# A change to a kernel

A Trainium2 kernel in raw Bass. Each change is traced through the code before it is run; then its result is given, and at the end why.

## The inputs

From the reference program:

~~~python
D_MODEL = 1024
BATCH = 1
SEQ = 1024
DEPTH = 1
DEC_BATCH = 8
DEC_SEQ = 8
PAST_LEN = 4096
PAGE_SIZE = 128
D_MIX = D_MODEL
D_ATTN = D_MIX // 2
D_CONV = D_MIX - D_ATTN
HEAD_DIM = 64
N_HEADS = D_ATTN // HEAD_DIM
N_IDX_HEADS = 8
IDX_DIM = 32
TOPK_MAX = 256
CONV_WIDTH = 3
D_FF = 4 * D_MODEL
N_BUCKETS = 32
MAX_DISTANCE = 128
Q_BLOCK = 128
EPS = 1e-6
ATTN_SCALE = HEAD_DIM ** -0.5
INDEX_SCALE = (IDX_DIM ** -0.5) * (N_IDX_HEADS ** -0.5)
SPLITS = (D_ATTN, D_ATTN, D_ATTN,
          N_IDX_HEADS * IDX_DIM, IDX_DIM,
          N_IDX_HEADS,
          D_CONV, D_CONV, D_CONV)
D_IN = sum(SPLITS)
kernel_name = "hymba_dsa_shortconv_decode_step"
_drawn_inputs = setup_inputs
def setup_inputs(seed: int = 0) -> dict:
    key = jax.random.key(seed)
    ks = jax.random.split(key, 20)
    n_pages = PAST_LEN // PAGE_SIZE
    in_use = DEC_BATCH * n_pages
    n_phys = in_use + max(1, in_use // 4)
    f32 = jnp.float32
    nrm = lambda k, shape, s=1.0: (jax.random.normal(k, shape, f32) * s)
    page_table = jax.random.permutation(ks[0], n_phys)[:in_use].reshape(DEC_BATCH, n_pages).astype(jnp.int32)
    return {
        "x_prompt": nrm(ks[1], (BATCH, SEQ, D_MODEL)),
        "x_sample": nrm(ks[2], (DEC_BATCH, DEC_SEQ, D_MODEL)),
        "cache_k": nrm(ks[3], (DEPTH, n_phys, PAGE_SIZE, N_HEADS, HEAD_DIM)),
        "cache_v": nrm(ks[4], (DEPTH, n_phys, PAGE_SIZE, N_HEADS, HEAD_DIM)),
        "cache_kidx": nrm(ks[5], (DEPTH, n_phys, PAGE_SIZE, IDX_DIM)),
        "state_conv": nrm(ks[6], (DEPTH, DEC_BATCH, CONV_WIDTH - 1, D_CONV)),
        "page_table": page_table,
        "rel_bias": nrm(ks[7], (N_BUCKETS, N_HEADS), 0.5),
        "g_mix": 1.0 + nrm(ks[8], (DEPTH, D_MODEL), 0.01),
        "w_in": nrm(ks[9], (DEPTH, D_MODEL, D_IN), D_MODEL ** -0.5),
        "conv_w": nrm(ks[10], (DEPTH, CONV_WIDTH, D_CONV), CONV_WIDTH ** -0.5),
        "w_out": nrm(ks[11], (DEPTH, D_MIX, D_MODEL), D_MIX ** -0.5),
        "g_mlp": 1.0 + nrm(ks[12], (DEPTH, D_MODEL), 0.01),
        "w_up": nrm(ks[13], (DEPTH, D_MODEL, D_FF), D_MODEL ** -0.5),
        "w_down": nrm(ks[14], (DEPTH, D_FF, D_MODEL), D_FF ** -0.5),
        "g_final": 1.0 + nrm(ks[15], (D_MODEL,), 0.01),
    }
def setup_inputs(seed=0):
    import zlib
    import numpy as np
    out = dict(_drawn_inputs(seed))
    spreads = {}
    factors = {}
    for name, (base, spread) in spreads.items():
        noise = np.random.default_rng([zlib.crc32(name.encode()), seed]).standard_normal(out[name].shape)
        drawn = base * np.exp(spread * noise) if base else spread * noise
        out[name] = __import__('jax').numpy.asarray(drawn.astype(out[name].dtype))
    for name, factor in factors.items():
        out[name] = (out[name] * factor).astype(out[name].dtype)
    return out
~~~

## The kernel

This version passes the check below. Parts that the changes do not touch are left out, as marked.

~~~python
from contextlib import ExitStack
import numpy as np
import concourse.bass as bass
from concourse import mybir
# ... lines 5 to 10 stand in the diff
U8 = mybir.dt.uint8
AX = mybir.AxisListType.X
ds = bass.ds
P = 128
D = 1024
KT = D // P
SEQ = 1024
NB = SEQ // P
DB, DS = 8, 8
SMP = DB * DS
TOK = SEQ + SMP
PAST, PAGE = 4096, 128
NPG = PAST // PAGE
NPAIR = NPG // 2
H, HD = 8, 64
IH, ID = 8, 32
DA = H * HD
# ... lines 28 to 36 left out
TILES = [(t * P, min(P, TOK - t * P)) for t in range((TOK + P - 1) // P)]
NT = len(TILES)
CH = [(0, 384), (384, 384), (768, TOK - 768)]
CW = 384
# ... lines 41 to 47 left out
SEGW = [(i + 1) * P for i in range(FIRST, NB)]
NEWC = 2 * NPG * P // 4
SEGW.append(NEWC + SMP)
NSEG = len(SEGW)
SEGO = [sum(SEGW[:s]) for s in range(NSEG)]
SMPSEG = NSEG - 1
SCW = sum(SEGW)
# ... lines 55 to 60 stand in the diff
    import math
    r = np.arange(P)
    c = np.zeros((P, KW), np.float32)
# ... lines 64 to 73 left out
    seld = np.zeros((P, DB, P), np.uint16)
# ... lines 75 to 77 left out
    own_head = ((q[:, None] // DS) == (np.arange(DA)[None, :] // HD)) * one
# ... lines 79 to 97 left out
    col = np.arange(NEWC)
# ... lines 99 to 111 left out
UNITS = []
# ... lines 113 to 149 left out
STEP_TURN = {H * (i + 1) + 2: i for i in range(NB)}
def build(nc, a, outs):
    ctx = ExitStack()
# ... lines 153 to 159 stand in the diff
        top = [0]
        def place(n, at=None):
# ... lines 162 to 168 stand in the diff
        xT = v3(xT_, a=KT)
        nT_, NTAT = place(KT * TOK)
        nT = v3(nT_, a=KT)
        mixT_, MIXAT = place(KT * TOK)
        mixT = v3(mixT_, a=KT)
        const, _ = place(KW)
# ... lines 175 to 187 stand in the diff
        wis = v3(wis_, a=NT)
        bS_, _ = place(192)
        rbd, _ = place(8)
        rb31, _ = place(8)
        cnt2, _ = place(8)
        pgidx_, _ = place(2)
        pgidx = pgidx_.bitcast(I32)
        small, _ = place(64)
        eps = small[:, 0:1]
# ... lines 197 to 201 left out
        ptb_, _ = place(DB * NPG)
        ptb = ptb_.bitcast(I32)
# ... lines 204 to 209 stand in the diff
        ulast_, _ = place(4 * 18)
        ulast = v3(ulast_, a=4)
        kT_, KTAT = place(4 * (TOK + 64))
        kT = v3(kT_, a=4)
        V_, VAT = place(NT * DA)
        V = v3(V_, a=NT)
        QIAT = top[0]
        qiT_, _ = place(2 * TOK)
        qiT = v3(qiT_, a=2)
        kiT4, _ = place(TOK)
        krow_, KRAT = place(2 * 512)
        krow = v3(krow_, a=2)
        kirep_, _ = place(2 * P, KRAT + 512)
        kirep = v3(kirep_, a=2)
        W0 = top[0]
        slab, _ = place(2 * KT * 512)
        slab = slab.rearrange("p (s k c) -> p s k c", s=2, k=KT)
        uw = 2 + SEQ + DB * (2 + DS)
# ... lines 228 to 235 stand in the diff
        ohs, _ = place(3072, KTAT)
        RQ_, _ = place(512, KTAT + 3072)
        RQ = RQ_.rearrange("p (q h r) -> p q h r", q=DS, h=H)
        kx, _ = place(4096, MIXAT)
        kiTc_, _ = place(4096, MIXAT + 4096)
        kiTc = v3(kiTc_, a=32)
        QiBD_, _ = place(2048, KTAT)
        QiBD = QiBD_.rearrange("p (b k h q) -> p b k h q", b=DB, k=4, h=IH)
        WB_, _ = place(1024, KTAT + 2048)
        WB = v3(WB_, a=DB)
        SEL_, _ = place(1024, KTAT + 3072)
        SEL = v3(SEL_, a=DB)
        wcol, _ = place(8, KTAT + 4096)
        relu_ = krow_
        relu = v3(relu_, a=2)
# ... lines 251 to 263 stand in the diff
        prob = v3(pr_, a=2)
        pT_, _ = place(2048, W0 + 2048)
        probT = pT_.rearrange("p (s k q) -> p s k q", s=2, k=NB)
        mnear_, _ = place(2048, W0 + 4096)
        mnear = mnear_.rearrange("p (h c) -> p h c", h=H)
        nbias_, _ = place(2048, W0 + 6144)
        nbias = nbias_.rearrange("p (h c) -> p h c", h=H)
        arow, _ = place(512, KRAT)
        rings = [place(4096, NTAT + 4096 * k)[0].rearrange("p (s k d) -> p s k d", s=4, k=2) for k in range(2)]
        kring, vring = rings
        KTb_, _ = place(2048, W0 + 8192)
        KTb = KTb_.rearrange("p (s a k) -> p s a k", s=4, a=4)
# ... lines 276 to 300 stand in the diff
        rb_in, ohp_in, ohs_in, rows_turned = sem("rb_in"), sem("ohp_in"), sem("ohs_in"), sem("rows_turned")
        cols_ready, eps_set, x_turned, xt_dve = sem("cols_ready"), sem("eps_set"), sem("x_turned"), sem("xt_dve")
        xt_act, sq_ready, sq_used, root_ready = sem("xt_act"), sem("sq_ready"), sem("sq_used"), sem("root_ready")
        norm_ready, pj_ready, pj_act, pj_dve = sem("norm_ready"), sem("pj_ready"), sem("pj_act"), sem("pj_dve")
        kirep_ready, conv_done, v_ready, v_act = sem("kirep_ready"), sem("conv_done"), sem("v_ready"), sem("v_act")
        vst, kist, ust, dve_step = sem("vst"), sem("kist"), sem("ust"), sem("dve_step")
        act_step, wi_ready, wi_out, wi_in = sem("act_step"), sem("wi_ready"), sem("wi_out"), sem("wi_in")
        sel_in, ulast_ready, ulast_turned, urow_ready = sem("sel_in"), sem("ulast_ready"), sem("ulast_turned"), sem("urow_ready")
        ix_ready, ix_relu, ix_acc, causal_done = sem("ix_ready"), sem("ix_relu"), sem("ix_acc"), sem("causal_done")
        kx_in, kx_turned, kc_act, kc_dve = sem("kx_in"), sem("kx_turned"), sem("kc_act"), sem("kc_dve")
        wb_ready, qib_ready, si_ready, si_relu = sem("wb_ready"), sem("qib_ready"), sem("si_ready"), sem("si_relu")
        si_sum, sc_out, rank_in, sel_done = sem("si_sum"), sem("sc_out"), sem("rank_in"), sem("sel_done")
        rbd_ready, bt_ready = sem("rbd_ready"), sem("bt_ready")
        bt_sb, bt_out, nbias_in, bs_ready = sem("bt_sb"), sem("bt_out"), sem("nbias_in"), sem("bs_ready")
        bs_done, mnear_ready, lg_ready, lg_max = sem("bs_done"), sem("mnear_ready"), sem("lg_ready"), sem("lg_max")
        p_ready, pt_ready, pt_act, pt_dve = sem("p_ready"), sem("pt_ready"), sem("pt_act"), sem("pt_dve")
        pv_done, arow_ready, arow_turned, blk_done = sem("pv_done"), sem("arow_ready"), sem("arow_turned"), sem("blk_done")
        seld_in, pd_ready, pd_done, od_ready = sem("seld_in"), sem("pd_ready"), sem("pd_done"), sem("od_ready")
        rq_ready, mx_ready, kt_used = sem("rq_ready"), sem("mx_ready"), sem("kt_used")
        qb_ready, k_used, v_used, kt_ready = sem("qb_ready"), sem("k_used"), sem("v_used"), sem("kt_ready")
        kt_act, kt_dve, folded, l_done = sem("kt_act"), sem("kt_dve"), sem("folded"), sem("l_done")
        exp_done = sem("exp_done")
# ... lines 323 to 328 stand in the diff
        slab_in = [sem(f"slab_in{n}") for n in range(8)]
        kring_in = [sem(f"kring_in{s}") for s in range(4)]
        vring_in = [sem(f"vring_in{s}") for s in range(4)]
        kst = [sem("k_stored0"), sem("k_stored1")]
        yst = [sem("y_stored0"), sem("y_stored1")]
        block = ctx.enter_context(nc.Block())
        w_in_v = a["w_in"].rearrange("l (k p) c -> p (l k) c", p=P)
        w_up_v = a["w_up"].rearrange("l (k p) c -> p (l k) c", p=P)
        w_dn_v = a["w_down"].rearrange("l (f p) c -> p (l f) c", p=P)
# ... lines 338 to 359 left out
            ptc.append(tot)
            tot += 1 if n // H < 4 else 2
# ... lines 362 to 367 stand in the diff
                sp.dma_start(xrow[t][0:P, :], rows_of(xp, xs, t)).then_inc(x_in[t], 16)
            sp.dma_start(const, a["c_main"]).then_inc(const_in, 16)
# ... lines 370 to 375 left out
            for t in range(2, NT):
                sp.dma_start(xrow[t][0:TILES[t][1], :], rows_of(xp, xs, t)).then_inc(x_in[t], 16)
            sp.dma_start(ptb, a["page_table"].rearrange("b g -> (b g)").rearrange("(o n) -> o n", o=1)
                         .broadcast_to([P, DB * NPG])).then_inc(ptab_in, 16)
# ... lines 380 to 401 left out
            sp.dma_start(wscr, wis[0:SMP, NT - 1, :]).then_inc(wi_out, 16)
# ... lines 403 to 405 left out
            for k in range(2):
                for h in range(IH):
                    sp.dma_start(wcol[k * 64 + h * 8:k * 64 + h * 8 + 8, :],
                                 wscr[:, h].rearrange("(b q) -> q b", b=DB), allow_slow_non_contiguous=True).then_inc(wi_in, 16)
            sp.wait_ge(pj_ready, NFIRST)
            load_slab(2)
            sp.wait_ge(v_ready, NT)
            load_slab(3)
            sp.wait_ge(si_sum, 32)
            sp.dma_start(RANK, a["c_rank"]).then_inc(rank_in, 16)
# ... lines 416 to 421 left out
            sp.dma_start(own_head_u[0:SMP, :], a["c_bd"]).then_inc(seld_in, 16)
            sp.wait_ge(ust, 32)
            sp.dma_start(seld_u, a["c_seld"]).then_inc(seld_in, 16)
            sp.wait_ge(ptab_in, 48)
            def pages(i, src, ring, ring_in, used):
# ... lines 427 to 429 left out
                for s in range(4):
                    sp.wait_ge(used, i * 4 + s + 1)
                    for g in range(2):
                        sp.dma_start(ring[64 * g:64 * g + 64, s, :, :],
                                     src[ds(ids[2 * s + g], 1), :, :].rearrange("o r (k d) -> (o r) k d", k=2)).then_inc(ring_in[s], 16)
            with sp.Fori(0, VLAG // 2) as i:
                pages(i, ck, kring, kring_in, k_used)
            with sp.Fori(VLAG // 2, LGN // 2) as i:
                pages(i, ck, kring, kring_in, k_used)
                pages(i - VLAG // 2, cv, vring, vring_in, v_used)
            with sp.Fori(LGN // 2, NSTEP // 2) as i:
                pages(i - VLAG // 2, cv, vring, vring_in, v_used)
            sp.wait_ge(pv_done, LGN)
            sp.wait_ge(kt_used, NTILE)
            for t in range(NT):
# ... lines 445 to 455 stand in the diff
                sp.dma_start(rows_of(yp, ys, t), yrow[t % 2][0:TILES[t][1], :]).then_inc(yst[t % 2], 16)
            sp.wait_ge(yst[0], 16 * 5)
            sp.wait_ge(yst[1], 16 * 4)
        @block.gpsimd
        def _(pool):
# ... lines 461 to 464 left out
            pool.wait_ge(x_turned, 2 * NT)
            pool.indirect_dma_start(kx, None, cki, bass.IndirectOffsetOnAxis(ap=pgidx[:, 0:1], axis=0)).then_inc(kx_in, 16)
            pool.wait_ge(pj_act, UCNT[UPOS[("idx", NT - 1)]])
# ... lines 468 to 486 left out
            for i in range(NB):
                c0 = P if i == 0 else 0
                m = (const[:, K_CAUS + c0:K_CAUS + 2 * P] if i < FIRST
                     else seg[i - FIRST][:, (i - 1) * P:(i + 1) * P])
                for h in range(H):
# ... lines 492 to 497 stand in the diff
            pool.wait_ge(kst[1], 16 * 4)
# ... lines 499 to 515 stand in the diff
                               ACT.Copy).then_inc(xt_act, 1)
# ... lines 517 to 523 stand in the diff
                    return
                act.wait_ge(pj_ready, u + 1)
                b = bank(u % NPB)
                if kind == "idx":
                    w = TILES[x][1]
                    ins = act.activation(kiw[0:w, x, :], b[0:w, 0:NIDX], ACT.Copy)
                elif kind == "qi":
# ... lines 531 to 560 left out
            for n in range(NIX):
# ... lines 562 to 565 left out
                act.activation(v, v, ACT.Relu).then_inc(ix_relu, 1)
# ... lines 567 to 572 left out
            for half in range(2):
# ... lines 574 to 578 left out
                for n in range(16 * half, 16 * half + 16):
# ... lines 580 to 582 left out
                    act.activation(relu[:, n % 2, :], bank(4 + n % 2), ACT.Relu).then_inc(si_relu, 1)
# ... lines 584 to 620 left out
            act.wait_ge(l_done, QKN[-1])
            for t, (o, w) in enumerate(TILES):
# ... lines 623 to 642 stand in the diff
                    act.wait_ge(yst[t % 2], 16 * (t // 2))
# ... lines 644 to 658 stand in the diff
            for t, (o, w) in enumerate(TILES):
                pe.wait_ge(x_in[t], 16)
                for g in range(2):
                    if t >= 4:
                        pe.wait_ge((xt_dve, xt_act)[g], t - 3)
                    for k in range(4):
                        i = pe.transpose(bank((2 * t + g) % 8)[:, k * P:k * P + w], xrow[t][0:w, (4 * g + k) * P:(4 * g + k + 1) * P],
# ... lines 666 to 668 left out
            pe.wait_ge(xt_dve, NT)
            pe.wait_ge(xt_act, NT)
            pe.transpose(bank(7)[:, 0:NROWS], prow, ident[0:NROWS, 0:NROWS]).then_inc(rows_turned, 1)
# ... lines 672 to 676 left out
            for t in range(3):
                out = bank(6)[64 * t:64 * t + 64, 0:P] if t < 2 else bank(6)[0:64, P:P + SMP]
                for q in range(DS):
                    o = (t * DS + q) * P
# ... lines 681 to 687 stand in the diff
                if u >= NPB and not NFIRST <= u < NFIRST + NPB:
                    pe.wait_ge(pj_act if UNITS[u - NPB][2] == "act" else pj_dve, UCNT[u - NPB])
                if u == 0:
                    pe.wait_ge(norm_ready, 3)
                    pe.wait_ge(bt_sb, 1)
                if kind == "idx":
# ... lines 694 to 713 left out
                else:
                    j, c = x
                    o, w = CH[c]
                    if kind == "qi":
                        s, col = 0, j * P
                    elif kind == "q":
                        s, col = 1, j * P
                        if x == (0, 0):
                            pe.wait_ge(slab_in[3], 16)
                    else:
                        s, col = j % 2, P * ("cg", "h", "bg").index(kind)
# ... lines 725 to 732 left out
            pe.wait_ge(pj_dve, UCNT[UPOS[("kit", NT - 1)]])
# ... lines 734 to 758 left out
            pe.wait_ge(v_act, NT)
# ... lines 760 to 809 left out
            def k_logits(n, tt):
                m = 2 * n + tt
                b, c = m // NPAIR, tt * P
                bias = m % NPAIR == NPAIR - 1
# ... lines 814 to 936 left out
            for t, (o, w) in enumerate(TILES):
                pe.wait_ge(x2_in[t], 16)
                for g in range(2):
                    if t >= 4:
                        pe.wait_ge((x2_dve, x2_act)[g], t - 3)
                    for k in range(4):
                        i = pe.transpose(bank((2 * t + g) % 8)[:, k * P:k * P + w], xrow2[t][0:w, (4 * g + k) * P:(4 * g + k + 1) * P],
                                         ident[0:w, 0:w])
                    i.then_inc(x2_turned, 1)
            pe.wait_ge(x2_dve, NT)
# ... lines 947 to 988 stand in the diff
                    for k in range(4):
                        i = pe.transpose(bank((2 * t + g) % 8)[0:w, k * P:(k + 1) * P], nT[:, 4 * g + k, o:o + w], ident)
                    i.then_inc(y_turned, 1)
        @block.vector
        def _(dve):
            steps = [0, 0]
            def link(ins):
# ... lines 996 to 1010 stand in the diff
                dve.tensor_copy(xT[:, 0:4, o:o + w], bank((2 * t) % 8).rearrange("p (a b) -> p a b", a=4)[:, :, 0:w]).then_inc(xt_dve, 1)
            dve.wait_ge(rows_turned, 1)
            link(dve.tensor_copy(colsT, bank(7)[:, 0:NROWS]))
            dve.tensor_copy(mm[:, 0:1], colsT[:, 0:1]).then_inc(cols_ready, 1)
            dve.wait_ge(rb_in, 32)
            dve.tensor_tensor(rbd[0:NBUCK, :], rbd[0:NBUCK, :], rb31[0:NBUCK, :], ALU.subtract).then_inc(rbd_ready, 1)
# ... lines 1017 to 1021 left out
                i = dve.tensor_copy(RQ[0:NBUCK, q, :, q], rbd[0:NBUCK, :])
            i.then_inc(rq_ready, 1)
# ... lines 1024 to 1030 stand in the diff
                w = TILES[t][1]
                dve.wait_ge(pj_act, UCNT[UPOS[("idx", t)]])
                if t >= 2:
# ... lines 1034 to 1036 left out
            def unit(u):
                kind, x, e = UNITS[u]
# ... lines 1039 to 1042 left out
                if kind == "h":
# ... lines 1044 to 1046 left out
                    if c < 2:
                        uu = ubuf[:, 2 + o:2 + o + w]
                        dve.tensor_tensor(uu, b[:, 0:w], uu, ALU.mult).then_inc(pj_dve, 1)
# ... lines 1050 to 1053 left out
                    dve.tensor_tensor(us, b[:, pw:w].rearrange("p (b t) -> p b t", b=DB), us, ALU.mult).then_inc(pj_dve, 1)
# ... lines 1055 to 1061 left out
                    for j in range(3):
# ... lines 1063 to 1069 left out
                        else:
                            dve.scalar_tensor_tensor(out=yp_, in0=ubuf[:, 2:2 + SEQ], scalar=cw, in1=yp_, op0=ALU.mult, op1=ALU.add)
                            dve.scalar_tensor_tensor(out=ys_, in0=usm[:, :, 2:10], scalar=cw, in1=ys_, op0=ALU.mult, op1=ALU.add).then_inc(conv_done, 1)
                            dve.wait_ge(conv_done, ch + 1)
                else:
                    dst = mixT[:, 4 + ch, o:o + w]
                    dve.tensor_tensor(dst, b[:, 0:w], dst, ALU.mult).then_inc(pj_dve, 1)
# ... lines 1077 to 1091 left out
            dve.tensor_scalar(wis[:, 0:NB, :], kiw[:, 0:NB, ID:NIDX], SCALE_I, None, ALU.mult).then_inc(dve_step, 1)
            dve.tensor_scalar(wis[0:SMP, NB, :], kiw[0:SMP, NB, ID:NIDX], SCALE_I, None, ALU.mult).then_inc(wi_ready, 1)
# ... lines 1094 to 1097 left out
            for n in range(NIX):
# ... lines 1099 to 1104 left out
                if h == 0:
                    dve.tensor_scalar(dst, v, wis[0:r, blk, h:h + 1], None, ALU.mult).then_inc(ix_acc, 1)
                else:
                    dve.wait_ge(ix_acc, n)
                    dve.scalar_tensor_tensor(out=dst, in0=v, scalar=wis[0:r, blk, h:h + 1], in1=dst, op0=ALU.mult, op1=ALU.add).then_inc(ix_acc, 1)
# ... lines 1110 to 1122 left out
            dve.tensor_tensor(WB, SEL, wcol.rearrange("p (b o) -> p b o", o=1).broadcast_to([P, DB, P]), ALU.mult).then_inc(wb_ready, 1)
# ... lines 1124 to 1192 left out
            dve.tensor_scalar(TM[0:64, NEWC:NEWC + SMP], smp[0:64, NEWC:NEWC + SMP], -1.0, -NEG, ALU.add, ALU.mult).then_inc(sel_done, 1)
            for s in range(SMPSEG):
# ... lines 1195 to 1201 left out
                dve.tensor_scalar(seg[s], seg[s], NEG, None, ALU.mult).then_inc(sel_done, 1)
# ... lines 1203 to 1220 left out
            def logit_max(n):
# ... lines 1222 to 1236 left out
                if far:
                    m = seg[i_ - FIRST][:, 0:far]
                    dve.tensor_tensor_reduce(pr[:, 0:far], v[:, 0:far], m, 1.0, LOW, ALU.add, ALU.max, mm[:, 0:1]).then_inc(dve_step, 1)
# ... lines 1240 to 1242 left out
                else:
                    link(dve.tensor_tensor_reduce(pr[:, far:w], v[:, far:w], mnear[:, h, c0:2 * P], 1.0, LOW, ALU.add, ALU.max, mm[:, 1:2]))
                    dve.tensor_scalar(nmx[:, n % 4:n % 4 + 1], mm[:, 1:2], -1.0, None, ALU.mult).then_inc(lg_max, 1)
# ... lines 1246 to 1252 left out
            def block_row(i_):
# ... lines 1254 to 1258 left out
                dve.tensor_tensor(arow.rearrange("p (h d) -> p h d", h=H), bank(3).rearrange("p (h d) -> p h d", h=H),
                                  rinv8.rearrange("p (h o) -> p h o", o=1).broadcast_to([P, H, HD]), ALU.mult).then_inc(arow_ready, 1)
# ... lines 1261 to 1289 left out
            for n in range(NSTEP):
                if n in STEP_OUT:
                    b = STEP_OUT[n]
                    dve.wait_ge(v_used, NPAIR * (b + 1) + 4)
                    dve.scalar_tensor_tensor(out=od[0:SMP, :], in0=bank(7)[0:SMP, :], scalar=drs[0:SMP, b % 2:b % 2 + 1],
                                             in1=own_head[0:SMP, :], op0=ALU.mult, op1=ALU.mult).then_inc(od_ready, 1)
                if n in STEP_MAX:
# ... lines 1297 to 1301 left out
                    dve.tensor_scalar(dneg[:, b % 2:b % 2 + 1], dmx, -1.0, None, ALU.mult).then_inc(mx_ready, 1)
# ... lines 1303 to 1320 left out
                    block_cols(STEP_TURN[n])
            for t, (o, w) in enumerate(TILES):
# ... lines 1323 to 1340 stand in the diff
                    dve.wait_ge(yst[t % 2], 16 * (t // 2))
                dve.tensor_copy(yrow[t % 2][0:w, 0:512], bank((2 * t) % 8)[0:w, :]).then_inc(yr_dve, 1)
NAMES = ["x_prompt", "x_sample", "cache_k", "cache_v", "cache_kidx", "state_conv", "page_table", "rel_bias",
         "g_mix", "w_in", "conv_w", "w_out", "g_mlp", "w_up", "w_down", "g_final"]
OUTS = [(1, SEQ, D), (DB, DS, D), (1, 1, SEQ, H, HD), (1, 1, SEQ, H, HD), (1, 1, SEQ, ID), (1, 1, 2, DC),
        (1, DB, DS, H, HD), (1, DB, DS, H, HD), (1, DB, DS, ID), (1, DB, 2, DC)]
# ... lines 1347 to 1360 left out
~~~

## The check

Each version is built for the chip and then run in the instruction-level simulator with its race detector on. The run must end, and the outputs must be finite and agree with the reference within bounds. A version can fail by a data race, a semaphore race, a deadlock, NaN or inf, wrong values, a read of memory that it has not written, or a refusal by the build. The simulator fills memory that was never written with NaN and refuses most reads of bytes that still belong to an earlier tile.

## Change 1, to the kernel above

~~~diff
--- before.py
+++ after.py
@@ -5,6 +5,7 @@
 from concourse.alu_op_type import AluOpType as ALU
 ACT = mybir.ActivationFunctionType
 F32 = mybir.dt.float32
+F32R = mybir.dt.float32r
 I32 = mybir.dt.int32
 BF16 = mybir.dt.bfloat16
 U16 = mybir.dt.uint16
@@ -55,6 +56,7 @@
 TIEBITS = 13
 R_GMIX, R_GMLP, R_GFIN, R_CW, R_ST = 0, KT, 2 * KT, 3 * KT, 3 * KT + 3 * (DC // P)
 NROWS = R_ST + DB * 2 * (DC // P)
+XW, LIMIT = KT * TOK, 52712
 K_ID, K_ONE, K_PAIR, K_M01, K_NF, K_CAUS, K_SQ = 0, 128, 256, 384, 448, 512, 768
 KW = 776
 def build_constants():
@@ -153,7 +155,12 @@
     with ctx:
         def sem(name):
             return ctx.enter_context(nc.semaphore(name))
-        arena = ctx.enter_context(nc.sbuf_tensor("arena", [P, 53200], F32))
+        x_region = ctx.enter_context(nc.sbuf_tensor("x_region", [P, XW], F32))
+        arena = ctx.enter_context(nc.sbuf_tensor("arena", [P, LIMIT - XW], F32))
+        params = ctx.enter_context(nc.sbuf_tensor("params", [P, NROWS + CW], F32))
+        def span(lo, hi):
+            assert hi <= XW or XW <= lo
+            return x_region[:, lo:hi] if hi <= XW else arena[:, lo - XW:hi - XW]
         psum = ctx.enter_context(nc.psum_tensor("psum", [P, 8, 512], F32))
         btab = nc.dram_tensor("bias_scratch", [H, P, 383], F32).ap()
         wscr = nc.dram_tensor("wi_scratch", [SMP, IH], F32).ap()
@@ -162,7 +169,7 @@
             if at is None:
                 at = top[0]
                 top[0] += n
-            return arena[:, at:at + n], at
+            return span(at, at + n), at
         def v3(ap, **k):
             return ap.rearrange("p (a b) -> p a b", **k)
         xT_, XAT = place(KT * TOK)
@@ -175,13 +182,12 @@
         ident = const[:, K_ID:K_ID + P]
         ones = const[:, K_ONE:K_ONE + P]
         pairsum = const[:, K_PAIR:K_PAIR + P]
-        colsT, _ = place(NROWS)
+        colsT, root = params[:, 0:NROWS], params[:, NROWS:NROWS + CW]
         ints_, _ = place(64)
         ints = ints_.bitcast(I32)
         tieb, _ = place(16)
         sq_, SQAT = place(2 * CW)
         sq = v3(sq_, a=2)
-        root, _ = place(CW)
         kiw_, _ = place(NT * NIDX)
         kiw = v3(kiw_, a=NT)
         wis_, _ = place(NT * IH)
@@ -204,6 +210,7 @@
         mm = small[:, 48:50]
         gm = small[:, 50:51]
         nmx = small[:, 52:56]
+        dst_, _ = place(32)
         rs8_, _ = place(16)
         rs8 = v3(rs8_, a=2)
         rinv8, _ = place(8)
@@ -228,8 +235,9 @@
         ubuf, _ = place(uw)
         usm = ubuf[:, 2 + SEQ:uw].rearrange("p (b t) -> p b t", b=DB)
         top[0] = W0 + 10240
-        assert top[0] <= 53200, top
-        xrow = [arena[:, MIXAT + 1024 * t:MIXAT + 1024 * (t + 1)] for t in range(8)] + [V_[:, 0:1024]]
+        HR = (top[0] + 7) // 8 * 8 - 8 - 2 * CW
+        assert top[0] <= LIMIT, top
+        xrow = [span(MIXAT + 1024 * t, MIXAT + 1024 * (t + 1)) for t in range(8)] + [V_[:, 0:1024]]
         prow = krow_[0:NROWS, 0:P]
         ohp, _ = place(383, VAT + 1024)
         btsb, _ = place(383, VAT + 1408)
@@ -251,13 +259,13 @@
         urow_, _ = place(512, KRAT)
         SC, SCAT = place(SCW, XAT)
         seg = [SC[:, o:o + w] for o, w in zip(SEGO, SEGW)]
-        junk = arena[:, XAT + SCW:XAT + SCW + 1584].bitcast(U8)
-        eqb = arena[:, XAT + SCW + 1584:XAT + SCW + 2096].bitcast(BF16)
+        junk = span(XAT + SCW, XAT + SCW + 1584).bitcast(U8)
+        eqb = span(XAT + SCW + 1584, XAT + SCW + 2096).bitcast(BF16)
         assert SCW + 2096 <= KT * TOK
-        RANK = arena[:, QIAT:QIAT + 1056].bitcast(U16)
-        TZ = arena[:, QIAT + 1056:QIAT + 2112].bitcast(U16)
-        cum = arena[:, QIAT + 2112:QIAT + 2624].bitcast(U16)
-        TM = arena[:, QIAT:QIAT + 1056].bitcast(BF16)
+        RANK = span(QIAT, QIAT + 1056).bitcast(U16)
+        TZ = span(QIAT + 1056, QIAT + 2112).bitcast(U16)
+        cum = span(QIAT + 2112, QIAT + 2624).bitcast(U16)
+        TM = span(QIAT, QIAT + 1056).bitcast(BF16)
         QB_, _ = place(2048, QIAT + 1056)
         QB = QB_.rearrange("p (b a c) -> p b a c", b=DB, a=4)
         pr_, _ = place(2048, W0)
@@ -276,25 +284,32 @@
         LW = NPAIR * P + SMP
         L_, LAT = place(2 * LW, XAT + SEGO[SMPSEG])
         L = v3(L_, a=2)
-        own_head_u = arena[:, LAT + 2 * LW:LAT + 2 * LW + DA // 2].bitcast(U16)
-        own_head = arena[:, LAT + 2 * LW:LAT + 2 * LW + DA // 2].bitcast(BF16)
+        own_head_u = span(LAT + 2 * LW, LAT + 2 * LW + DA // 2).bitcast(U16)
+        own_head = span(LAT + 2 * LW, LAT + 2 * LW + DA // 2).bitcast(BF16)
         assert SEGO[SMPSEG] + 2 * LW + DA // 2 <= KT * TOK
-        seld_u = arena[:, KRAT + 512:KRAT + 1024].bitcast(U16)
-        seld = v3(arena[:, KRAT + 512:KRAT + 1024].bitcast(BF16), a=DB)
+        seld_u = span(KRAT + 512, KRAT + 1024).bitcast(U16)
+        seld = v3(span(KRAT + 512, KRAT + 1024).bitcast(BF16), a=DB)
         PTd_, _ = place(2 * 384, SQAT)
         PTd = v3(PTd_, a=2)
         od, _ = place(DA, NTAT + 8192)
-        dst_, _ = place(32, SQAT + 768)
         dmax = v3(dst_[:, 0:18], a=2)
         dmx, dsw, dneg, dsum, drs = dst_[:, 18:19], dst_[:, 19:20], dst_[:, 20:22], dst_[:, 22:24], dst_[:, 24:26]
-        xrow2 = [arena[:, W0 + 1024 * t:W0 + 1024 * (t + 1)] for t in range(NT)]
-        wout = v3(arena[:, KTAT:KTAT + 8192], a=KT)
-        wup = v3(arena[:, W0:W0 + 4096], a=KT)
-        wdn = v3(arena[:, W0 + 4096:W0 + 8192], a=4)
-        assert 8192 <= 4608 + 8 * DA
-        hT_, _ = place(4 * TOK, MIXAT)
-        hT = v3(hT_, a=4)
-        yrow = [arena[:, MIXAT + 1024 * s:MIXAT + 1024 * (s + 1)] for s in range(2)]
+        xrow2 = [span(W0 + 1024 * t, W0 + 1024 * (t + 1)) for t in range(NT)]
+        wout = v3(span(KTAT, KTAT + 8192), a=KT)
+        def split(name, n, hi_at, lo_at, a):
+            hi = nc.alloc_sbuf_tensor_at(name + "_hi", [P, n], F32R, offset=4 * hi_at).ap()
+            lo = nc.alloc_sbuf_tensor_at(name + "_lo", [P, n], F32R, offset=4 * lo_at).ap()
+            full = nc.alloc_sbuf_tensor_at(name + "_full", [P, n], F32, offset=4 * lo_at).ap()
+            return v3(hi, a=a), v3(lo, a=a), v3(full, a=a)
+        HW_ = 4 * CW
+        hrelu = v3(nc.alloc_sbuf_tensor_at("hrelu", [P, 2 * CW], F32, offset=4 * HR).ap(), a=2)
+        MB = (KTAT + 7) // 8 * 8
+        n_hi, n_lo, n_full = split("n", KT * TOK, MIXAT, NTAT, KT)
+        wd_hi, wd_lo, wd_full = split("wdn", 4096, MB, MB + 4096, 4)
+        h_hi, h_lo, h_full = split("h", 2 * HW_, MB + 8192, MB + 8192 + 2 * HW_, 2 * 4)
+        wu_hi, wu_lo, wu_full = split("wup", 4096, MB + 12288 + 4 * HW_, MB + 8192 + 4 * HW_, KT)
+        assert MB + 16384 + 4 * HW_ <= HR
+        yrow = [span(MIXAT + 1024 * s, MIXAT + 1024 * (s + 1)) for s in range(2)]
         def bank(b):
             return psum[:, b, :]
         const_in, rows_in, ptab_in, pgidx_in = sem("const_in"), sem("rows_in"), sem("ptab_in"), sem("pgidx_in")
@@ -323,6 +338,8 @@
         wout_in, x2_turned, x2_dve, x2_act = sem("wout_in"), sem("x2_turned"), sem("x2_dve"), sem("x2_act")
         wup_in, wdn_in, wo_ready, wo_done = sem("wup_in"), sem("wdn_in"), sem("wo_ready"), sem("wo_done")
         up_ready, h_ready, dn_ready, y_done = sem("up_ready"), sem("h_ready"), sem("dn_ready"), sem("y_done")
+        wup_hi, wup_lo, wdn_hi, wdn_lo, h_act = sem("wup_hi"), sem("wup_lo"), sem("wdn_hi"), sem("wdn_lo"), sem("h_act")
+        pool_turns = sem("pool_turns")
         y_turned, up_relu, yr_act, yr_dve = sem("y_turned"), sem("up_relu"), sem("yr_act"), sem("yr_dve")
         x_in = [sem(f"x_in{t}") for t in range(NT)]
         x2_in = [sem(f"x2_in{t}") for t in range(NT)]
@@ -362,6 +379,11 @@
         pcount = [0]
         for n in range(LGN):
             pcount.append(pcount[-1] + (1 if n // H >= 4 else 0))
+        def stat_bank(r, c):
+            return c if r == 0 else 6 + c % 2
+        GROUP = [(kind, c, j) for kind, c in (("up", 0), ("up", 1), ("down", 0), ("up", 2), ("down", 1), ("down", 2))
+                 for j in range(4 if kind == "up" else KT)]
+        GCNT = [sum(x[0] == kind for x in GROUP[:u]) for u, (kind, _, _) in enumerate(GROUP)]
         @block.sync
         def _(sp):
             for t in range(2):
@@ -445,11 +467,14 @@
                 sp.dma_start(xrow2[t][0:TILES[t][1], :], rows_of(xp, xs, t)).then_inc(x2_in[t], 16)
             sp.dma_start(wout, w_out_v).then_inc(wout_in, 16)
             sp.wait_ge(x2_turned, 2 * NT)
-            with sp.Fori(0, 8) as g:
-                sp.wait_ge(up_ready, g * 12 + 1)
-                sp.dma_start(wup, w_up_v[:, :, ds(g * 512, 512)]).then_inc(wup_in, 16)
-                sp.wait_ge(dn_ready, g * 24 + 1)
-                sp.dma_start(wdn, w_dn_v[:, ds(g * 4, 4), :]).then_inc(wdn_in, 16)
+            sp.dma_start(wu_full, w_up_v[:, :, 0:512]).then_inc(wup_in, 16)
+            sp.wait_ge(wo_ready, 3 * KT)
+            sp.dma_start(wd_full, w_dn_v[:, 0:4, :]).then_inc(wdn_in, 16)
+            with sp.Fori(1, 8) as g:
+                sp.wait_ge(up_ready, g * 12)
+                sp.dma_start(wu_full, w_up_v[:, :, ds(g * 512, 512)]).then_inc(wup_in, 16)
+                sp.wait_ge(dn_ready, g * 24)
+                sp.dma_start(wd_full, w_dn_v[:, ds(g * 4, 4), :]).then_inc(wdn_in, 16)
             for t in range(NT):
                 sp.wait_ge(yr_act, t + 1)
                 sp.wait_ge(yr_dve, t + 1)
@@ -492,6 +517,19 @@
                     if i:
                         pool.wait_ge(lg_max, H * (i - 1) + h + 1)
                     pool.tensor_tensor(mnear[:, h, c0:2 * P], nbias[:, h, c0:2 * P], m, ALU.add).then_inc(mnear_ready, 1)
+            with pool.Fori(0, 8) as g:
+                pool.wait_ge(wup_in, g * 16 + 16)
+                pool.sem_inc(pool_turns, 1)
+                pool.tensor_copy(wu_hi, wu_full).then_inc(wup_hi, 1)
+                pool.wait_ge(wup_hi, g + 1)
+                pool.sem_inc(pool_turns, 1)
+                pool.tensor_tensor(wu_lo, wu_full, wu_hi, ALU.subtract).then_inc(wup_lo, 1)
+                pool.wait_ge(wdn_in, g * 16 + 16)
+                pool.sem_inc(pool_turns, 1)
+                pool.tensor_copy(wd_hi, wd_full).then_inc(wdn_hi, 1)
+                pool.wait_ge(wdn_hi, g + 1)
+                pool.sem_inc(pool_turns, 1)
+                pool.tensor_tensor(wd_lo, wd_full, wd_hi, ALU.subtract).then_inc(wdn_lo, 1)
             pool.wait_ge(kist, 16 * NT)
             pool.wait_ge(vst, 16 * NT)
             pool.wait_ge(kst[0], 16 * 5)
@@ -499,17 +537,17 @@
             pool.wait_ge(ust, 32)
         @block.scalar
         def _(act):
-            def rms(r):
-                for c, (o, w) in enumerate(CH):
-                    for k in range(KT):
-                        n = 24 * r + 8 * c + k
-                        if n >= 2:
-                            act.wait_ge(sq_used, n - 1)
-                        act.activation(sq[:, n % 2, 0:w], xT[:, k, o:o + w], ACT.Square).then_inc(sq_ready, 1)
-                    act.wait_ge(sq_used, 24 * r + 8 * c + 8)
-                    if 3 * r + c >= 1:
-                        act.wait_ge(norm_ready, 3 * r + c)
-                    act.activation(root[:, 0:w], psum[:, c, 0:w], ACT.Sqrt, bias=eps, scale=1.0 / D).then_inc(root_ready, 1)
+            def rms(r, c):
+                o, w = CH[c]
+                for k in range(KT):
+                    n = 24 * r + 8 * c + k
+                    if n >= 2:
+                        act.wait_ge(sq_used, n - 1)
+                    act.activation(sq[:, n % 2, 0:w], xT[:, k, o:o + w], ACT.Square).then_inc(sq_ready, 1)
+                act.wait_ge(sq_used, 24 * r + 8 * c + 8)
+                if 3 * r + c >= 1:
+                    act.wait_ge(norm_ready, 3 * r + c)
+                act.activation(root[:, 0:w], psum[:, stat_bank(r, c), 0:w], ACT.Sqrt, bias=eps, scale=1.0 / D).then_inc(root_ready, 1)
             for t, (o, w) in enumerate(TILES):
                 act.wait_ge(x_turned, 2 * t + 2)
                 act.activation(xT[:, 4:8, o:o + w], bank((2 * t + 1) % 8).rearrange("p (a b) -> p a b", a=4)[:, :, 0:w],
@@ -517,7 +555,8 @@
             act.wait_ge(xt_dve, NT)
             act.wait_ge(xt_act, NT)
             act.wait_ge(eps_set, 1)
-            rms(0)
+            for c in range(3):
+                rms(0, c)
             def unit(u):
                 kind, x, e = UNITS[u]
                 if e != "act":
@@ -623,20 +662,34 @@
                 act.wait_ge(x2_turned, 2 * t + 2)
                 act.activation(xT[:, 4:8, o:o + w], bank((2 * t + 1) % 8).rearrange("p (a b) -> p a b", a=4)[:, :, 0:w],
                                ACT.Copy).then_inc(x2_act, 1)
-            act.wait_ge(wo_done, 3 * KT)
-            rms(1)
-            with act.Fori(0, 8) as g:
-                for u in range(12):
-                    f, c = divmod(u, 3)
+            for c in range(3):
+                act.wait_ge(wo_done, KT * (c + 1))
+                rms(1, c)
+            def mlp(g):
+                for u, (kind, c, f) in enumerate(GROUP):
+                    if kind == "down":
+                        continue
                     o, w = CH[c]
-                    act.wait_ge(up_ready, g * 12 + u + 2)
-                    if u == 0:
-                        act.wait_ge(dn_ready, g * 24 + 1)
-                    act.activation(hT[:, f, o:o + w], bank(u % 6)[:, 0:w], ACT.Relu).then_inc(up_relu, 1)
-                    act.wait_ge(up_relu, g * 12 + u + 1)
-                    act.activation(hT[:, f, o:o + w], hT[:, f, o:o + w], ACT.Square).then_inc(h_ready, 1)
-            act.wait_ge(y_done, 8 * 24 + 1)
-            rms(2)
+                    i = GCNT[u]
+                    act.wait_ge(up_ready, g * 12 + i + 1)
+                    if not (isinstance(g, int) and g == 0 and i < 2):
+                        act.wait_ge(h_act, g * 12 + i - 1)
+                    act.activation(hrelu[:, i % 2, 0:w], bank(u % 6)[:, 0:w], ACT.Relu).then_inc(up_relu, 1)
+                    if f == 0 and c == 0 and not isinstance(g, int) or f == 0 and c == 0 and g:
+                        act.wait_ge(dn_ready, g * 24)
+                    if f == 0 and c == 2:
+                        act.wait_ge(dn_ready, g * 24 + KT)
+                    act.wait_ge(up_relu, g * 12 + i + 1)
+                    act.activation(h_full[:, 4 * (c % 2) + f, 0:w], hrelu[:, i % 2, 0:w], ACT.Square)
+                    act.activation(h_hi[:, 4 * (c % 2) + f, 0:w], hrelu[:, i % 2, 0:w], ACT.Square).then_inc(h_act, 1)
+            mlp(0)
+            with act.Fori(1, 7) as g:
+                mlp(g)
+            mlp(7)
+            act.wait_ge(h_act, 96)
+            for c in range(3):
+                act.wait_ge(y_done, 7 * 24 + KT * (c + 1))
+                rms(2, c)
             for t, (o, w) in enumerate(TILES):
                 act.wait_ge(y_turned, 2 * t + 2)
                 if t >= 2:
@@ -644,15 +697,14 @@
                 act.activation(yrow[t % 2][0:w, 512:1024], bank((2 * t + 1) % 8)[0:w, :], ACT.Copy).then_inc(yr_act, 1)
         @block.tensor
         def _(pe):
-            def rms(r):
-                for c, (o, w) in enumerate(CH):
-                    for k in range(KT):
-                        n = 24 * r + 8 * c + k
-                        pe.wait_ge(sq_ready, n + 1)
-                        i = pe.matmul(psum[:, c, 0:w], ones, sq[:, n % 2, 0:w], start=(k == 0), stop=(k == KT - 1))
-                        i.then_inc(sq_used, 1)
-            pe.sem_inc(up_ready, 1)
-            pe.sem_inc(dn_ready, 1)
+            def rms(r, c):
+                o, w = CH[c]
+                if r and c == 2:
+                    pe.wait_ge(root_ready, 3 * r + 1)
+                for k in range(KT):
+                    n = 24 * r + 8 * c + k
+                    pe.wait_ge(sq_ready, n + 1)
+                    pe.matmul(psum[:, stat_bank(r, c), 0:w], ones, sq[:, n % 2, 0:w], start=(k == 0), stop=(k == KT - 1)).then_inc(sq_used, 1)
             pe.sem_inc(k_used, 4)
             pe.sem_inc(v_used, 4)
             pe.wait_ge(const_in, 16)
@@ -681,7 +733,8 @@
                     i = pe.matmul(out, RQ_[0:NBUCK, q * 64:(q + 1) * 64], ohs[0:NBUCK, o:o + out.shape[1]],
                                   start=(q == 0), stop=(q == DS - 1), skip_group_check=True)
             i.then_inc(bs_ready, 1)
-            rms(0)
+            for c in range(3):
+                rms(0, c)
             def unit(u):
                 kind, x, e = UNITS[u]
                 b = bank(u % NPB)
@@ -947,42 +1000,71 @@
             pe.wait_ge(x2_act, NT)
             pe.wait_ge(wout_in, 16)
             for u in range(3 * KT):
-                j, c = divmod(u, 3)
+                c, j = divmod(u, KT)
                 o, w = CH[c]
+                if u == 2 * KT:
+                    rms(1, 0)
                 if u >= 6:
                     pe.wait_ge(wo_done, u - 5)
                 for k in range(KT):
                     i = pe.matmul(bank(u % 6)[:, 0:w], wout[:, k, j * P:(j + 1) * P], mixT[:, k, o:o + w], start=(k == 0), stop=(k == KT - 1))
                 i.then_inc(wo_ready, 1)
-            pe.wait_ge(wo_done, 3 * KT)
-            rms(1)
-            pe.wait_ge(norm_ready, 6)
-            with pe.Fori(0, 8) as g:
-                pe.wait_ge(wup_in, g * 16 + 16)
-                for u in range(12):
-                    f, c = divmod(u, 3)
+            rms(1, 1)
+            def mlp(g):
+                first = isinstance(g, int) and g == 0
+                last = isinstance(g, int) and g == 7
+                pe.wait_ge(wup_lo, g + 1)
+                for u, (kind, c, j) in enumerate(GROUP):
                     o, w = CH[c]
+                    b = bank(u % 6)[:, 0:w]
+                    if j == 0 and kind == "up" and first:
+                        pe.wait_ge(norm_ready, 4 + c)
                     if u < 6:
-                        pe.wait_ge(y_done, g * 24 + 1)
+                        if first:
+                            pe.wait_ge(wo_done, 3 * KT - 5 + u)
+                        else:
+                            pe.wait_ge(y_done, g * 24 - 5 + u)
+                    elif GROUP[u - 6][0] == "up":
+                        pe.wait_ge(up_relu, g * 12 + GCNT[u - 6] + 1)
                     else:
-                        pe.wait_ge(up_relu, g * 12 + u - 5)
-                    for k in range(KT):
-                        i = pe.matmul(bank(u % 6)[:, 0:w], wup[:, k, f * P:(f + 1) * P], nT[:, k, o:o + w], start=(k == 0), stop=(k == KT - 1))
-                    i.then_inc(up_ready, 1)
-                pe.wait_ge(wdn_in, g * 16 + 16)
-                pe.wait_ge(h_ready, g * 12 + 12)
-                for u in range(24):
-                    j, c = divmod(u, 3)
-                    o, w = CH[c]
-                    if u >= 6:
-                        pe.wait_ge(y_done, g * 24 + u - 4)
-                    for f in range(4):
-                        i = pe.matmul(bank(u % 6)[:, 0:w], wdn[:, f, j * P:(j + 1) * P], hT[:, f, o:o + w], start=(f == 0), stop=(f == 3))
-                    i.then_inc(dn_ready, 1)
-            pe.wait_ge(y_done, 8 * 24 + 1)
-            rms(2)
-            pe.wait_ge(norm_ready, 9)
+                        pe.wait_ge(y_done, g * 24 + GCNT[u - 6] + 1)
+                    if kind == "up":
+                        col = slice(j * P, (j + 1) * P)
+                        for k in range(KT):
+                            pe.matmul(b, wu_hi[:, k, col], n_hi[:, k, o:o + w], start=(k == 0), stop=False)
+                            pe.matmul(b, wu_hi[:, k, col], n_lo[:, k, o:o + w], start=False, stop=False)
+                            i = pe.matmul(b, wu_lo[:, k, col], n_hi[:, k, o:o + w], start=False, stop=(k == KT - 1))
+                        i.then_inc(up_ready, 1)
+                    else:
+                        if j == 0:
+                            if c == 0:
+                                pe.wait_ge(wdn_lo, g + 1)
+                            pe.wait_ge(h_ready, g * 12 + 4 * (c + 1))
+                        col = slice(j * P, (j + 1) * P)
+                        for f in range(4):
+                            hf = 4 * (c % 2) + f
+                            pe.matmul(b, wd_hi[:, f, col], h_hi[:, hf, 0:w], start=(f == 0), stop=False)
+                            pe.matmul(b, wd_hi[:, f, col], h_lo[:, hf, 0:w], start=False, stop=False)
+                            i = pe.matmul(b, wd_lo[:, f, col], h_hi[:, hf, 0:w], start=False, stop=(f == 3))
+                        i.then_inc(dn_ready, 1)
+                    if first and u == 3:
+                        rms(1, 2)
+                    if last and (kind, c, j) == ("down", 1, KT - 1):
+                        rms(2, 0)
+                if last:
+                    rms(2, 1)
+                    rms(2, 2)
+            mlp(0)
+            with pe.Fori(1, 7) as g:
+                mlp(g)
+            mlp(7)
             for t, (o, w) in enumerate(TILES):
+                if t % 3 == 0:
+                    pe.wait_ge(norm_ready, 7 + t // 3)
+                if t == 0:
+                    pe.wait_ge(y_done, 8 * 24)
+                if t == 3:
+                    pe.wait_ge(root_ready, 9)
                 for g in range(2):
                     if t >= 4:
                         pe.wait_ge((yr_dve, yr_act)[g], t - 3)
@@ -996,15 +1078,18 @@
                 ins.then_inc(dve_step, 1)
                 steps[1] += 1
                 dve.wait_ge(dve_step, steps[0] + steps[1])
-            def rms(r):
-                for c, (o, w) in enumerate(CH):
-                    dve.wait_ge(root_ready, 3 * r + c + 1)
-                    link(dve.reciprocal(root[:, 0:w], root[:, 0:w]))
-                    for k in range(KT):
-                        i = dve.scalar_tensor_tensor(out=nT[:, k, o:o + w], in0=xT[:, k, o:o + w], scalar=colsT[:, r * KT + k:r * KT + k + 1],
-                                                     in1=root[:, 0:w], op0=ALU.mult, op1=ALU.mult)
-                    i.then_inc(norm_ready, 1)
-            dve.sem_inc(y_done, 1)
+            def rms(r, c):
+                o, w = CH[c]
+                dve.wait_ge(root_ready, 3 * r + c + 1)
+                link(dve.reciprocal(root[:, 0:w], root[:, 0:w]))
+                for k in range(KT):
+                    i = dve.scalar_tensor_tensor(out=(n_full if r == 1 else nT)[:, k, o:o + w], in0=xT[:, k, o:o + w], scalar=colsT[:, r * KT + k:r * KT + k + 1],
+                                                 in1=root[:, 0:w], op0=ALU.mult, op1=ALU.mult)
+                if r == 1:
+                    link(i)
+                    link(dve.tensor_copy(n_hi[:, :, o:o + w], n_full[:, :, o:o + w]))
+                    i = dve.tensor_tensor(n_lo[:, :, o:o + w], n_full[:, :, o:o + w], n_hi[:, :, o:o + w], ALU.subtract)
+                i.then_inc(norm_ready, 1)
             dve.memset(eps, EPS).then_inc(eps_set, 1)
             for t, (o, w) in enumerate(TILES):
                 dve.wait_ge(x_turned, 2 * t + 1)
@@ -1024,7 +1109,8 @@
             dve.wait_ge(bs_ready, 1)
             dve.tensor_copy(bS_[:, 0:P], bank(6)[:, 0:P])
             dve.tensor_copy(bS_[0:64, P:P + SMP], bank(6)[0:64, P:P + SMP]).then_inc(bs_done, 1)
-            rms(0)
+            for c in range(3):
+                rms(0, c)
             link(dve.memset(ubuf[:, 0:2], 0.0))
             stc = colsT[:, R_ST:NROWS].rearrange("p (b s c) -> p b s c", b=DB, s=2)
             def kirep_make(t):
@@ -1323,18 +1409,36 @@
                 dve.wait_ge(x2_turned, 2 * t + 1)
                 dve.tensor_copy(xT[:, 0:4, o:o + w], bank((2 * t) % 8).rearrange("p (a b) -> p a b", a=4)[:, :, 0:w]).then_inc(x2_dve, 1)
             for u in range(3 * KT):
-                j, c = divmod(u, 3)
+                c, j = divmod(u, KT)
                 o, w = CH[c]
                 dve.wait_ge(wo_ready, u + 1)
                 dve.tensor_tensor(xT[:, j, o:o + w], bank(u % 6)[:, 0:w], xT[:, j, o:o + w], ALU.add).then_inc(wo_done, 1)
-            rms(1)
-            with dve.Fori(0, 8) as g:
-                for u in range(24):
-                    j, c = divmod(u, 3)
+                if u == 2 * KT + 1:
+                    rms(1, 0)
+            rms(1, 1)
+            rms(1, 2)
+            def mlp(g):
+                for u, (kind, c, j) in enumerate(GROUP):
                     o, w = CH[c]
-                    dve.wait_ge(dn_ready, g * 24 + u + 2)
-                    dve.tensor_tensor(xT[:, j, o:o + w], bank(u % 6)[:, 0:w], xT[:, j, o:o + w], ALU.add).then_inc(y_done, 1)
-            rms(2)
+                    i = GCNT[u]
+                    if kind == "up":
+                        hf = 4 * (c % 2) + j
+                        dve.wait_ge(h_act, g * 12 + i + 1)
+                        dve.tensor_tensor(h_lo[:, hf, 0:w], h_full[:, hf, 0:w], h_hi[:, hf, 0:w], ALU.subtract).then_inc(h_ready, 1)
+                    else:
+                        dve.wait_ge(dn_ready, g * 24 + i + 1)
+                        if not isinstance(g, int) or g:
+                            dve.wait_ge(y_done, g * 24 + i - 23)
+                        dve.tensor_tensor(xT[:, j, o:o + w], bank(u % 6)[:, 0:w], xT[:, j, o:o + w], ALU.add).then_inc(y_done, 1)
+                    if isinstance(g, int) and g == 7 and (kind, c, j) == ("down", 2, 1):
+                        rms(2, 0)
+            dve.wait_ge(wo_done, 3 * KT)
+            mlp(0)
+            with dve.Fori(1, 7) as g:
+                mlp(g)
+            mlp(7)
+            rms(2, 1)
+            rms(2, 2)
             for t, (o, w) in enumerate(TILES):
                 dve.wait_ge(y_turned, 2 * t + 1)
                 if t >= 2:
~~~

### Trace

1. The diff, hunk by hunk.
- Adds `F32R`, `XW = KT*TOK = 8704` and `LIMIT = 52712`.
- Splits the arena into `x_region`, `arena` and `params`; `span` picks the tensor.
- Moves `colsT` and `root` to `params`, and gives `dst_` its own 32 words.
- Rewrites raw slices as `span`; adds `HR`.
- Lays `n_`, `wdn_`, `h_`, `wup_` hi/lo/full and `hrelu` over the arena at fixed offsets; drops `hT`, `wup`, `wdn`.
- Adds semaphores `wup_hi/lo`, `wdn_hi/lo`, `h_act`, `pool_turns`, plus `stat_bank`, `GROUP`, `GCNT`.
- SP: first weight groups are peeled; the waits are renumbered.
- Pool: an 8-trip loop splits weights.
- ACT, PE, DVE: `rms(r, c)` runs per chunk, `mlp(g)` is peeled at 0 and 7, the initial `sem_inc`s go, and waits at the output transposes change.

2. Space. 34816 + (52712-8704)*4 + (100+384)*4 = 34816 + 176032 + 1936 = 212784 bytes. The Trainium skill's SBUF page gives about 208 KiB usable, 212992 bytes. The old arena took 212800, so the sum is smaller. The printed places give KTAT 28834, VAT 33442, QIAT 38050, W0 42338 and top 52578, if left-out lines 197 to 201 place nothing; 134 words of slack remain under `assert top[0] <= LIMIT`.

3. Do the fixed offsets meet the places they mean? `offset=4 * hi_at` is absolute, and `place` counts from `x_region`. With `x_region` first, MIXAT is 17408 and NTAT 8704, both multiples of 8. How the builder bases the first tensor is not printed, so this stays a small residue of doubt. With base zero, `n_lo` is 8704..17408 and `n_hi` 17408..26112, which ends exactly at `const`. MB = 28840: `wd` 28840..37032, `h` 37032..43176, `wu_lo` 43176..47272, `wu_hi` 47272..51368. HR = 51808, `hrelu` ends at 52576. The printed assert needs 51368 <= 51808, which holds.

4. Does any new buffer overwrite live data? `wd_full` is at 32936..37032 over `wout` (28834..37026); `sp.wait_ge(wo_ready, 3 * KT)` precedes it. `wu_full` lies over `xrow2`; `sp.wait_ge(x2_turned, 2 * NT)` precedes it. `wu_hi` also lies over `xrow2`, and Pool waits for `wup_in`, which follows that. `h_full` and `h_lo` overlap `xrow2[0]` from 42338, first written by ACT after `up_ready`, hence after those transposes.
`h_hi` covers the last two tiles of `V` (to 38050), which `wout` never reached. PE reads of V precede `up_ready`. The V output stores end in `vst`, awaited in print only at Pool's end. The older `wout` load already overlapped V tiles 0 to 6, and one shared count of 16*NT is the only printed total. Nothing printed shows a failure.

5. `n_hi` over `mixT`. DVE calls `rms(1, 0)` after unit u = 17 while PE may run units 18 to 23. Those read `mixT[:, k, 768:1088]`; the write is `n_hi[:, :, 0:384]`, same row pitch of 1088, so the bytes differ. Chunk 0 readers, u = 0..7, ended before `wo_ready` 18. Chunk 1 is written after the loop has waited for `wo_ready` 24. Disjoint, then ordered.

6. Norm split. The eight `scalar_tensor_tensor`s end in `link(i)`, the copy to `n_hi` is linked, then the subtract writes `n_lo` in place over `n_full`, element on element. The Trainium skill's PSUM page calls the VectorE queue strict FIFO, and the linked semaphore covers the read-after-write. All `link` calls of `rms` lie outside `Fori`, since the `rms(2, 0)` inside `mlp` runs only for integer 7; their step counts stay static.

7. Start of the second norm. ACT waits `wo_done` 8, squares chunk 0; PE meets it at u = 16; root_ready 4 follows; DVE reaches it after `wo_done` 18. PE's u = 23 needs `wo_done` 18, already given. ACT chunk 1 needs 16, chunk 2 needs 24, which DVE gives before its `rms(1, 1)`. PE runs `rms(1, 1)`, then four up units on `norm_ready` 4, then `rms(1, 2)`. Up chunk 1 waits 5, chunk 2 waits 6. No cycle. `root` reuse is held by ACT's `norm_ready` 3r+c.

8. Statistic banks 6, 7, 6. Chunk 2 of r = 1 waits root_ready 4, of r = 2 waits 7: both release bank 6. From r = 1 to r = 2 the ACT root read comes before the new squares on the same queue, and PE waits for those squares. MLP units use `u % 6`, never 6 or 7.

9. Banks 0 to 5 in `mlp`. GROUP has 36 entries: up 0-7, down 8-15, up 16-19, down 20-35. For u < 6 the earlier user is unit 30+u, down index 18+u; that needs y_done (g-1)*24+19+u = g*24-5+u, as written. For g = 0 it is wo unit 18+u, count 19+u, as written. For u = 14 the earlier is u = 8, down index 0, `y_done` g*24+1. For u = 20 it is u = 14, index 6, count 7. For u = 22 it is up index 8, `up_relu` g*12+9. All agree.

10. The h slots. `hrelu` slot i%2 waits `h_act` g*12+i-1: at g = 1, i = 0 that is 11, the tenth-index unit of the same parity. Chunks 0 and 2 share slots 0-3; chunk 2 waits `dn_ready` g*24+8, chunk 0 of the next trip g*24. The slots are also free of DVE's subtract, since PE waited on `h_ready` before reading. `h_act` sits on the second Square only; ACT is FIFO, so `h_full` is complete too. `h_ready` counts 4, 8, 12 match the up order.

11. Weights. Pool reads `wu_full` into `wu_hi`, waits `wup_hi` g+1, then subtracts in place; PE waits `wup_lo` g+1. The next load waits `up_ready` g*12, exact now that the seeding increment is gone. `wd` does likewise with `dn_ready` g*24. SP order wup(g), wdn(g) and Pool order agree with PE, which needs wdn only after eight up units. `pool_turns` has no waiter. GpSimd touches only SBUF here, and each core handles its own partitions.

12. Each product takes hi*hi + hi*lo + lo*hi with both operands F32R and the output in fp32 PSUM, `start` only on the first. ACT makes `h_full` and `h_hi` from the same `hrelu`, so the split is consistent. Only the tiny lo*lo term is lost. The Trainium skill does not say how F32R rounds on write.

13. The tail. PE calls `rms(2, 0)` after down chunk 1 of g = 7; ACT has all up units by then and waits y_done 176. DVE writes `nT` over `n_lo` after down (2,1), later than all up matmuls. PE's down 2 needs only earlier `y_done`s and the `h_ready`s of up chunk 2, so nothing circles. Transposes wait norm_ready 7, 8, 9 at t = 0, 3, 6; y_done 192 frees banks 0-5, and `root_ready` 9 at t = 3 frees 6 and 7. `yrow` over `n_hi` is written after `y_turned`.

14. Every count agrees. The riskiest new access is the `n_hi` write over `mixT` during chunk 2's projection, closed by the disjoint columns of `CH` and by `dve.wait_ge(wo_ready, u + 1)`. Remaining doubt is the absolute offsets and the V stores. The forecast is a pass.

Verdict before the run: it passes the check (chance of passing: 76 in 100).

### Result

The version failed with a data race.

~~~text
RaceCondition: Single-core race (core 0)
READ(x_region) without proper synchronization with prior op WRITE(n_full_52) which is DVE instruction #1512, but this READ is only synchronized with DVE instructions through #1511.
Prior Instruction I-13459 : DVE TensorScalarPtr wait:S[dve_step]>=541 out=[dt.float32@n_full_52_set:[[8704, 128], [1, 384]]] in=[dt.float32@x_region_set:[[8704, 128], [1, 384]], dt.float32@params_set+8:[[484, 128], [1, 1]], dt.float32@params_set+100:[[484, 128], [1, 384]]] op0=AluOpType.mult reverse0=False op1=AluOpType.mult reverse1=False apply_transpose=False is_tensor_scalar_addr=False is_scalar_tensor_tensor=True is_tensor_tensor_scan=False negate_second_output=False 
Current Instruction I-13463 : DVE TensorScalarPtr out=[dt.float32@n_full_52_set+4352:[[8704, 128], [1, 384]]] in=[dt.float32@x_region_set+4352:[[8704, 128], [1, 384]], dt.float32@params_set+12:[[484, 128], [1, 1]], dt.float32@params_set+100:[[484, 128], [1, 384]]] op0=AluOpType.mult reverse0=False op1=AluOpType.mult reverse1=False apply_transpose=False is_tensor_scalar_addr=False is_scalar_tensor_tensor=True is_tensor_tensor_scan=False negate_second_output=False 
~~~

## Trying a fix

Step 3 left this as a doubt. I-13459 writes `n_full`, k = 0, words 0 to 383; I-13463 reads `x_region` from word 4352, `xT` at k = 4. They share bytes only if `x_region` does not start at zero. With `n_full` absolute at 4 * NTAT = 34816 bytes, word 8704, the overlap puts the start of `x_region` above word 3968, byte 15872; 212800 padded bytes below 229376 put it at 16576 or lower. That fits the 16 KiB descriptor scratch, plus perhaps up to 192 bytes. The `offset=` lines in `split` and for `hrelu` omit this base, so all aliases sit too low. A repair must add it. Since its last 192 bytes are not printed, the aliases get 16576 and 48 words of room before `const`. `xT`, `const` and `params` then stay untouched.

~~~diff
--- before.py
+++ after.py
@@ -58,4 +58,5 @@
 NROWS = R_ST + DB * 2 * (DC // P)
 XW, LIMIT = KT * TOK, 52712
+SB_AT, SB_PAD = 16576, 48
 K_ID, K_ONE, K_PAIR, K_M01, K_NF, K_CAUS, K_SQ = 0, 128, 256, 384, 448, 512, 768
 KW = 776
@@ -179,4 +180,5 @@
         mixT_, MIXAT = place(KT * TOK)
         mixT = v3(mixT_, a=KT)
+        top[0] += SB_PAD
         const, _ = place(KW)
         ident = const[:, K_ID:K_ID + P]
@@ -298,10 +300,11 @@
         wout = v3(span(KTAT, KTAT + 8192), a=KT)
         def split(name, n, hi_at, lo_at, a):
-            hi = nc.alloc_sbuf_tensor_at(name + "_hi", [P, n], F32R, offset=4 * hi_at).ap()
-            lo = nc.alloc_sbuf_tensor_at(name + "_lo", [P, n], F32R, offset=4 * lo_at).ap()
-            full = nc.alloc_sbuf_tensor_at(name + "_full", [P, n], F32, offset=4 * lo_at).ap()
+            hi = nc.alloc_sbuf_tensor_at(name + "_hi", [P, n], F32R, offset=SB_AT + 4 * hi_at).ap()
+            lo = nc.alloc_sbuf_tensor_at(name + "_lo", [P, n], F32R, offset=SB_AT + 4 * lo_at).ap()
+            full = nc.alloc_sbuf_tensor_at(name + "_full", [P, n], F32, offset=SB_AT + 4 * lo_at).ap()
             return v3(hi, a=a), v3(lo, a=a), v3(full, a=a)
         HW_ = 4 * CW
-        hrelu = v3(nc.alloc_sbuf_tensor_at("hrelu", [P, 2 * CW], F32, offset=4 * HR).ap(), a=2)
+        assert HR + 2 * CW + SB_PAD <= LIMIT
+        hrelu = v3(nc.alloc_sbuf_tensor_at("hrelu", [P, 2 * CW], F32, offset=SB_AT + 4 * HR).ap(), a=2)
         MB = (KTAT + 7) // 8 * 8
         n_hi, n_lo, n_full = split("n", KT * TOK, MIXAT, NTAT, KT)
~~~

Aliases now start 0 to 48 words above their named places. `n_hi` ends by word 26160, where `const` now starts; `hrelu` ends by 52672, under LIMIT; the top is likely 52626. The column skew lets `n_hi` reach 48 columns into the next `CH` chunk, whose readers have ended by then. The inferred base, a left-out allocation and a fault hidden by this one, such as the V stores under `h_hi`, remain as risks. Chance of passing: 66 in 100.

The patched version passed the check.

The pass confirms the missing offset, but not the exact start of `x_region`: any start from 16384 to 16576 leaves the aliases 0 to 48 words high, which the room before `const` absorbs. It was not run on a chip. The patch cures the fault with no added wait, keeps the whole change and gives up 48 words of `arena`. `SB_AT` is still a literal, tied by no assert to where the allocator puts `x_region`.

## Why change 1 failed

Rule: views at fixed addresses must count from the same base as the tensors they overlay, or have room that absorbs the difference. The code and the message give it; the SBUF page's 16 KiB DMA scratch points the same way. Before the change `nT` and `xT` were both slices of one `arena`, so they stayed apart wherever it began. A chip with this layout would be harmed too: the norm overwrites residual values still needed, and a wait between the two would not save them.

The trace in hindsight. Step 3 saw the place and dropped it: "How the builder bases the first tensor is not printed, so this stays a small residue of doubt. With base zero". Step 2 had just taken 208 KiB as usable out of 224, the missing 16 KiB being DMA scratch. Trying a start of 16384 puts the first 4096 words of `n_full` inside `x_region`.

Steps 4 and 5 then compared word numbers from two different origins, 4096 words or more apart. Step 5's outcome for `n_hi` chunk 0 against the last projection units survives only by luck: with a start from 16384 to 16576 the shifted writes stay within columns 208 to 639 of `mixT`, still short of 768. Step 6 looked at the in-place subtract and missed that the first four of the eight multiplies (k = 0 to 3) write over `xT` planes 4 to 7, which the same loop reads later. Step 13 took `nT` to lie exactly over `n_lo` and `yrow` over `n_hi`, from the same mixed origins. Step 14 ranked the wrong access as riskiest. The counts in steps 7 to 11 and 13 do not bear on this fault, and the patched version passed with them as they were.

To carry over. When a change mixes views at absolute SBUF offsets with tensors from the allocator, find the allocator's first byte (here past the DMA scratch) and compare both in bytes from one origin before testing any overlap.
